# A change to a kernel

A Trainium2 kernel in Tile for eight cores. Each change is traced through the code before it is run; then its result is given, and at the end why.

## The inputs

From the reference program:

~~~python
D_MODEL = 1024
BATCH = 1
SEQ = 1024
DEPTH = 1
A_WIDTH = D_MODEL // 2
A_HEAD = 64
A_HEADS = A_WIDTH // A_HEAD
A_DECAY_RANK = 64
A_ICLR_RANK = 64
A_GATE_RANK = 128
GN_EPS = 64e-5
B_WIDTH = D_MODEL // 2
B_BLOCKS = 8
B_BLOCK = B_WIDTH // B_BLOCKS
CONV_WIDTH = 4
LRU_C = 8.0
IN_COLS = 3 * A_WIDTH + 2 * B_WIDTH + 2 * D_MODEL
N_GROUPS = 4
EXPERTS_PER_GROUP = 8
N_EXPERTS = N_GROUPS * EXPERTS_PER_GROUP
TOP_K = 2
D_EXPERT = 256
EPS = 1e-6
kernel_name = 'hybrid_rwkv7_rglru_hmoe_adaln'
~~~

## The kernel

This version passes the check below. Parts that the changes do not touch are left out, as marked.

~~~python
import math
from concourse import mybir
import concourse.bass as bass
from concourse.libnrt import PhysicalAddress
from concourse.replica_groups import get_dma_mask_from_physical, logical_to_physical_core_id
from concourse.kernels.custom_comms.mesh import tile_mesh_alltoall_device, tile_mesh_allgather_device
A = mybir.AluOpType
F = mybir.ActivationFunctionType
BF = mybir.dt.bfloat16
F32 = mybir.dt.float32
I32 = mybir.dt.int32
U32 = mybir.dt.uint32
# ... lines 13 to 276 stand in the diff
        "w0": c1, "a0": c1, "k_k": c1, "k_a": c1, "r_k": (None, ALLC, None), "lnx_g": c1, "lnx_b": c1,
        "conv_w": (None, None, None, ALLC), "conv_b": c1, "b_rgate": c1, "b_igate": c1, "lam": c1,
        "w2": (None, None, ALLC), "a2": (None, None, ALLC), "g2": (None, None, ALLC),
        "w_rgate": (None, ALLC, None, None), "w_igate": (None, ALLC, None, None),
    }
def kernel(tc, ins, outs):
    nc = tc.nc
    V, S, PE, PL, SY = nc.vector, nc.scalar, nc.tensor, nc.gpsimd, nc.sync
    pid = nc.partition_id()
    ins = {k: v[:] for k, v in ins.items()}
    outs = [o[:] for o in outs]
    with tc.sbuf_pool(name="sb", bufs=1) as sb, tc.psum_pool(name="ps", bufs=8) as pp:
        def T(name, shape, dt=F32):
            return sb.tile(shape, dt, name=name, tag=name, offset=OFFS[name])
        ps_n = [0]
        def PS(dt=F32):
            ps_n[0] += 1
            return pp.tile([128, 512 if dt == F32 else 1024], dt, name="ps%d" % ps_n[0], tag="ps")
        H = [slice(0, 64), slice(64, 128)]
        mm = PE.matmul
        with tc.manual_schedule():
# ... lines 298 to 307 left out
            vc = vec_tile("vc", [("c", 8)], SY)
            wa1 = T("wa1", [128, 8, 256], BF)
            wada = ins["w_ada"][0].rearrange("(k p) c -> p k c", p=128)
            S.dma_start(out=wa1[:], in_=wada[:, :, bass.ds(pid * 256, 256)])
            x_sb = T("x_sb", [128, 8, 1024], BF)
# ... lines 313 to 315 left out
            v1a = vec_tile("v1a", [("g_mix", 8), ("b_ada", 48), ("mu_wag", 24)], SY)
            xload(1)
            m1s = T("m1s", [128, 2])
            wv = ins["w_in"][0].rearrange("(k p) c -> p k c", p=128)
            win = T("win", [128, 8, 5, 64], BF)
            wl = T("wl", [128, 8, 256], BF)
# ... lines 322 to 332 left out
            onesf = T("onesf", [128, 128])
            PL.memset(onesf[:], 1.0)
            idf = T("idf", [128, 128])
            PL.affine_select(idf[:], onesf[:], [[-1, 128]], A.is_equal, 0.0, base=0, channel_multiplier=1)
            mhalf = T("mhalf", [128, 8])
            V.memset(mhalf[:], -0.5)
            eps = T("eps", [128, 4])
# ... lines 340 to 343 left out
            dg = T("dg", [128, 1025])
            V.memset(dg[:, 0:1], 0.0)
            xT = T("xT", [128, 8, 1025], BF)
            V.memset(xT[:, :, 0:1], 0.0)
            cur = T("cur", [128, 4, 516])
            V.memset(cur[0:64, :, 0:4], 0.0)
            idb = T("idb", [128, 128], BF)
# ... lines 351 to 356 left out
            vct = T("vct", [128, 8])
# ... lines 358 to 360 left out
            th_c = T("th_c", [128, 8])
            S.activation(th_c[:], vct[:], F.Tanh, scale=0.5)
            ca = T("ca", [128, 8])
            V.scalar_tensor_tensor(ca[:], th_c[:], 1.0, vct[:], A.add, A.mult)
            V.tensor_scalar(ca[:], ca[:], 0.5, None, A.mult)
            chl = T("chl", [128, 8, 2], BF)
            V.tensor_copy(chl[:, :, 0], ca[:])
            V.tensor_tensor(chl[:, :, 1], ca[:], chl[:, :, 0], A.subtract)
            def xtrans(i):
                pt = PS(BF)
# ... lines 371 to 373 left out
            ss = T("ss", [128, 8])
            sqs = T("sqs", [128, 1024])
            sqd = T("sqd", [128, 1024])
# ... lines 377 to 389 left out
            m1t = T("m1t", [128, 4])
# ... lines 391 to 393 left out
            m1g = T("m1g", [128, 8, 2])
            tile_mesh_allgather_device(tc, m1g[:], m1s[:], "R P F -> S P R F", replica_groups=G8)
            late_loads()
            lg = T("lg", [128, 8, 512], BF)
            lctx = tc.collective(replica_groups=G8, shared_outs=[lg[:]], sems=1)
            lcc = lctx.__enter__()
            v2 = T("v2", [18, 64], BF)
# ... lines 401 to 409 left out
            wa2 = T("wa2", [128, 8, 768], BF)
            SY.dma_start(out=wa2[:, :, 0:512], in_=wada[:, :, bass.ds(pid * 512 + 2048, 512)])
            SY.dma_start(out=wa2[:, :, 512:768], in_=ins["w_ada_f"].rearrange("(k p) c -> p k c", p=128)[:, :, bass.ds(pid * 256, 256)])
            wrg = T("wrg", [128, 2, 64], BF)
# ... lines 414 to 416 left out
            w2s = T("w2s", [128, 64], BF)
            SY.dma_start(out=w2s[0:64, :], in_=ins["w2"][0])
            SY.dma_start(out=w2s[64:128, :], in_=ins["a2"][0])
            g2s = T("g2s", [128, 64], BF)
            SY.dma_start(out=g2s[:], in_=ins["g2"][0])
            v1b = vec_tile("v1b", [("g_ffn", 8), ("g_final", 8), ("b_ada_f", 16)], SY)
            wgc = [T("wgc%d" % b, [128, 8, 512], BF) for b in range(4)]
            for b in range(4):
                SY.dma_start(out=wgc[b][:], in_=wv[:, :, 2560 + b * 512:2560 + (b + 1) * 512])
            blk = T("blk", [128, 128])
            PL.memset(blk[:], 0.0)
            PL.memset(blk[0:64, 0:64], 1.0)
# ... lines 429 to 457 stand in the diff
            pv1 = PS(BF)
            PE.transpose(pv1[:, 0:80], v1a[:], idb[0:80, 0:80])
            v1t = T("v1t", [128, 80])
            V.tensor_copy(v1t[:], pv1[:, 0:80])
            for i in range(4):
                xtrans(i)
# ... lines 464 to 476 stand in the diff
            s1 = T("s1", [128, 8])
            V.scalar_tensor_tensor(s1[:], mod1[:, 8:16], 1.0, VC("g_mix"), A.add, A.mult)
            b1hl = T("b1hl", [128, 8, 2], BF)
            V.tensor_copy(b1hl[:, :, 0], b1)
            V.tensor_tensor(b1hl[:, :, 1], b1, b1hl[:, :, 0], A.subtract)
            whi = T("whi", [128, 8, 320], BF)
            wlo = T("wlo", [128, 8, 320], BF)
            def wscale(k, lo, hi):
                wk = win[:, k, lo:hi, :].rearrange("p q c -> p (q c)")
                S.activation(whi[:, k, lo * 64:hi * 64], wk, F.Copy, scale=s1[:, k:k + 1])
                V.scalar_tensor_tensor(wlo[:, k, lo * 64:hi * 64], wk, s1[:, k:k + 1], whi[:, k, lo * 64:hi * 64], A.mult, A.subtract)
# ... lines 488 to 492 left out
            gb = T("gb", [128, 512])
# ... lines 494 to 508 left out
            def ev_mul(q, pq):
                V.tensor_tensor(cur[:, q, 4:516], pq[:], R[:], A.mult)
            def ev_bias(q):
                S.activation(cur[:, q, 4:516], cur[:, q, 4:516], F.Identity, bias=bias[:, q:q + 1])
            def ev_halo(q):
                V.tensor_copy(cur[64:128, q, 0:4], cur[0:64, q, 512:516])
            def evict(q, pq):
                ev_mul(q, pq)
                ev_bias(q)
                ev_halo(q)
# ... lines 519 to 523 left out
            lwF = T("lwF", [128, 8, 256])
            PL.tensor_copy(lwF[:, :, 0:128], wl[:, :, 0:128])
            PL.tensor_copy(lwF[:, :, 128:256], wl[:, :, 128:256])
            rs0 = T("rs0", [128, 8])
            V.tensor_scalar(rs0[:], ss[:], 1.0 / 1024, 1e-6, A.mult, A.add)
            rstd = T("rstd", [128, 8])
# ... lines 530 to 543 left out
            xo = T("xo", [128, 8, 129], BF)
            V.tensor_copy(xo[:], xT[:, :, bass.ds(pid * 128, 129)])
            R = T("R", [128, 512])
            V.tensor_copy(R[:], pR[:])
            Ro = T("Ro", [128, 129])
            V.tensor_copy(Ro[:], pRo[:, 0:129])
            ho = T("ho", [128, 8, 129])
# ... lines 551 to 597 left out
            cv = T("cv", [128, 18])
            V.tensor_copy(cv[:], pv2[:, 0:18])
            CV = lambda n, j=0: cv[:, c2[n] + j:c2[n] + j + 1]
            cx = T("cx", [128, 16])
# ... lines 602 to 604 left out
            mix = T("mix", [128, 3, 512])
            rr_, kk_, vv_ = mix[:, 0, :], mix[:, 1, :], mix[:, 2, :]
            tmqs = {}
            def mix_a(q):
                tmqs[q] = T("tmq%d" % q, [128, 512])
                S.activation(tmqs[q][:], cur[:, q, 4:516], F.Copy, scale=cx[:, q:q + 1])
            def mix_b(q):
                V.scalar_tensor_tensor(mix[:, q, :], cur[:, q, 3:515], CV("mu", q), tmqs[q][:], A.mult, A.add)
            def mixq(q):
                mix_a(q)
                mix_b(q)
            la = T("la", [128, 2, 128])
            lp = T("lp", [128, 2, 2, 128], BF)
# ... lines 618 to 627 left out
            lcc.remote_dma_broadcast_einops(lg[:], lp[:].rearrange("p a b c -> p (a b c)"), remote_sem=lcc.sems[0], repeat="R P F -> S P R F")
            lcc.wait_inc(lcc.sems[0], 16, acquire=[lg[:]])
            lctx.__exit__(None, None, None)
            lgv = lg[:].rearrange("p r (a b c) -> p r a b c", a=2, b=2)
# ... lines 632 to 635 left out
            sqk = T("sqk", [128, 512])
# ... lines 637 to 644 left out
            tl = T("tl", [128, 4])
# ... lines 646 to 652 left out
            lnk = T("lnk", [128, 512])
# ... lines 654 to 656 left out
            V.tensor_tensor(cx[:, 9:10], tl[:, 2:3], tl[:, 3:4], A.add)
            V.tensor_scalar(cx[:, 9:10], cx[:, 9:10], 4.0, None, A.mult)
            hhl = T("hhl", [128, 2, 8, 128], BF)
            V.tensor_copy(hhl[:, 0], ho[:, :, 1:129])
            V.tensor_tensor(hhl[:, 1], ho[:, :, 1:129], hhl[:, 0], A.subtract)
            kkn = T("kkn", [128, 512])
            V.scalar_tensor_tensor(kkn[:], kk_, CV("k_k"), lnk[:], A.mult, A.mult)
            pq2u = project_units(2)
            adv(pq2u, 4)
            evict(3, pq3)
            xc = T("xc", [128, 512])
# ... lines 668 to 677 stand in the diff
                    pgt = PS()
                    for j in range(4):
                        n = 0
                        for k in range(8):
                            for l in range(2):
                                mm(pgt[:, j * 128:(j + 1) * 128], wgc[b][:, k, j * 128:(j + 1) * 128], hhl[:, l, k, :], start=n == 0, stop=n == 15)
                                n += 1
                                if n % 4 == 0:
                                    gdone[b] = (pgt, b * 16 + j * 4 + n // 4)
                                    yield
            gdone = {}
            gu = gate_units()
            def fill(n):
                for _ in range(n):
                    next(gu, None)
            def gate_tanh(b):
                S.activation(tg[:, b * 4:b * 4 + 4, :].rearrange("p a t -> p (a t)"), gdone[b][0][:], F.Tanh, scale=0.5)
            pz, pa, pgg = PS(), PS(), PS()
            for h in range(2):
# ... lines 697 to 707 stand in the diff
            fl = lambda t: t[:].rearrange("p c t -> p (c t)")
            S.activation(fl(lw), pz[:], F.Tanh, scale=0.5, bias=cx[:, 3:4])
            ta = T("ta", [128, 512])
            S.activation(ta[:], pa[:], F.Tanh, scale=0.5, bias=cx[:, 4:5])
# ... lines 712 to 717 stand in the diff
            S.activation(Pi[:], Sc[:], F.Exp, scale=CW)
            S.activation(Pm[:, :, 1:65], Sc[:], F.Exp, scale=-CW)
            gat = T("gat", [128, 512])
            S.copy(gat[:], pgg[:])
            c8 = lambda ap: ap.rearrange("p (c t) -> p c t", c=8)
            kf = T("kf", [128, 512])
# ... lines 724 to 731 stand in the diff
            V.tensor_tensor(ar[:, :, 0, :], c8(kkn[:]), Pm[:, :, 0:64], A.mult)
# ... lines 733 to 739 stand in the diff
            brt = T("brt", [1, 36], BF)
            SY.dma_start(out=brt[:, 0:4], in_=ins["b_rg"])
            SY.dma_start(out=brt[:, 4:36], in_=ins["b_re"])
            hall = nc.dram_tensor("hall", [1024, 1024], BF)
            ybuf = nc.dram_tensor("ybuf", [1024, 1024], BF)
            zer = T("zer", [128, 1024], BF)
            def prod(width, lhs, rhs):
                nb = (8 * width) // 512
                ts = [PS() for _ in range(nb)]
                per = 512 // width
                for c in range(8):
                    for h in range(2):
                        mm(ts[c // per][H[h], (c % per) * width:(c % per + 1) * width], lhs(c, h), rhs(c, h), start=True, stop=True)
                return ts
            bt_l = lambda c, h: bt_[H[h], c, :]
            kt_l = lambda c, h: kt_[H[h], c, :]
            ar_l = lambda c, h: ar[H[h], c, :, :].rearrange("p a t -> p (a t)")
            a_l = lambda c, h: ar[H[h], c, 0, :]
            idh = lambda c, h: idf[H[h], H[h]]
            nidh = lambda c, h: nid[H[h], H[h]]
# ... lines 760 to 816 stand in the diff
            PL.tensor_copy(brf[:], brt[:])
            PL.memset(zer[:], 0.0)
            SY.dma_start(out=ybuf[:].rearrange("(r p) d -> p r d", p=128), in_=zer[:].unsqueeze(1).to_broadcast([128, 8, 1024]))
            onesb = T("onesb", [128, 128], BF)
            PL.memset(onesb[:], 1.0)
            ustr = T("ustr", [128, 128], BF)
            PL.affine_select(ustr[:], onesb[:], [[1, 128]], A.is_gt, 0.0, base=0, channel_multiplier=-1)
            PL.tensor_tensor(ustr[:], ustr[:], onesb[:], A.subtract)
            thr = T("thr", [128, 7])
            PL.iota(thr[:], [[128, 7]], base=128, channel_multiplier=0, allow_small_or_imprecise_dtypes=True)
            io11 = T("io11", [128, 11])
            PL.iota(io11[:], [[128, 11]], base=1, channel_multiplier=0, allow_small_or_imprecise_dtypes=True)
            io128 = T("io128", [128, 128])
            PL.iota(io128[:], [[1, 128]], base=0, channel_multiplier=0, allow_small_or_imprecise_dtypes=True)
            io20 = T("io20", [128, 20])
            PL.iota(io20[:], [[1, 20]], base=0, channel_multiplier=0, allow_small_or_imprecise_dtypes=True)
            vid = T("vid", [128, 8, 2])
            PL.iota(vid[:, :, 0], [[0, 8]], base=0, channel_multiplier=1, allow_small_or_imprecise_dtypes=True)
            PL.iota(vid[:, :, 1], [[128, 8]], base=-4096, channel_multiplier=0, allow_small_or_imprecise_dtypes=True)
            j128 = T("j128", [128, 4, 8])
            PL.iota(j128[:], [[128, 4], [0, 8]], base=1, channel_multiplier=0, allow_small_or_imprecise_dtypes=True)
            jofs = T("jofs", [128, 4])
            PL.iota(jofs[:], [[128, 4]], base=-384, channel_multiplier=0, allow_small_or_imprecise_dtypes=True)
            m018 = T("m018", [128, 4, 8])
            PL.memset(m018[:], 1.0)
            PL.memset(m018[:, :, 0:1], 0.0)
            NX = 5
            xgs = [T("xg%d" % i, [128, 1024], BF) for i in range(NX)]
            for t in xgs:
# ... lines 846 to 851 stand in the diff
            S.activation(ti[:], pg[1][:], F.Tanh, scale=0.5, bias=cx[:, 8:9])
            sv = T("sv", [128, 512])
            V.tensor_scalar(sv[:], tr[:], cx[:, 9:10], cx[:, 9:10], A.mult, A.add)
            V.scalar_tensor_tensor(ti[:], ti[:], 1.0, xc2[:], A.add, A.mult)
            tsv = tr
            S.activation(tsv[:], sv[:], F.Tanh)
            av = T("av", [128, 512])
            S.activation(av[:], sv[:], F.Exp, scale=-1.0)
# ... lines 860 to 922 stand in the diff
                    px = PS()
                    for j in range(4):
                        sel = idb[0:48, j0 + b * 4 + j:j0 + b * 4 + j + 1].to_broadcast([48, 128])
                        mm(px[:, j * 128:(j + 1) * 128], sel, mt[:, 0, :], start=True, stop=dt == BF)
                        if dt == F32:
                            mm(px[:, j * 128:(j + 1) * 128], sel, mt[:, 1, :], start=False, stop=True)
                    S.copy(t[:, b * 512:(b + 1) * 512], px[:])
                return t
            M = T("M", [128, 8, 128])
            fill(2)
            pM = prod(128, sq(T6t), sq(X))
            for b in range(2):
                (S.copy if b else V.tensor_copy)(M[:, b * 4:b * 4 + 4, :], pM[b][:].rearrange("p (c t) -> p c t", c=4))
# ... lines 936 to 941 stand in the diff
                p = PS()
                for c in range(8):
                    for h in range(2):
                        o = p[H[h], c * 64:(c + 1) * 64]
                        mm(o, l1(c, h), r1(c, h), start=True, stop=False)
                        mm(o, l2(c, h), r2(c, h), start=False, stop=True)
                return p
            Psi = T("Psi", [128, 8, 128])
            PL.memset(Psi[:], 0.0)
            V.tensor_tensor(Psi[:, :, 64:128], p8(prod2(sq(Bt), m2_l, sq(Kt), sq(Vt))), Pm[:, :, 64:65].to_broadcast([128, 8, 64]), A.mult)
            rkk = T("rkk", [128, 512])
            V.scalar_tensor_tensor(rkk[:], rr_, CV("r_k"), k2[:], A.mult, A.mult)
            W = tt("W")
            V.tensor_tensor(W[:], p8(prod(64, m1_l, sq(Arb))[0]), ar[:, :, 1, :], A.add)
            Y0 = T("Y0", [128, 512])
            S.copy(Y0[:], prod2(m2_l, sq(Arb), sq(Vt), sq(Ark))[:])
            ysd = T("ysd", [128, 8, 2, 128], BF)
            def ysplit(src, dp, h, lo_eng):
                d = ysd[H[dp], h * 4:h * 4 + 4, :, :]
                s4 = src[H[h], :].rearrange("p (r t) -> p r t", r=4)
                S.copy(d[:, :, 0, :], s4)
                if h == dp:
                    V.tensor_tensor(d[:, :, 1, :], s4, d[:, :, 0, :], A.subtract)
                else:
                    f = T("sh%d%d" % (dp, h), [128, 512])
                    S.copy(f[H[dp], :], src[H[h], :])
# ... lines 968 to 974 stand in the diff
            V.tensor_copy(St[:, 0, 0:64], id2[:])
            pG = PS()
            pY = PS()
            bon = T("bon", [128, 512])
            gg = T("gg", [128, 512])
            gbn = T("gbn", [128, 512])
            Gs = T("Gs", [128, 512])
            H8 = T("H8", [128, 64])
            for c in range(8):
                pc = PS()
# ... lines 985 to 1008 left out
            Y = T("Y", [128, 512])
# ... lines 1010 to 1012 left out
            yb = T("yb", [128, 512])
            V.tensor_tensor(yb[:], hb[:], gl[:], A.mult)
            fill(4)
            ysq = T("ysq", [128, 512])
# ... lines 1017 to 1021 left out
            v1u = T("v1u", [128, 32])
            V.tensor_copy(v1u[:], pvb[:, 0:32])
            mod2 = T("mod2", [128, 48])
# ... lines 1025 to 1031 left out
            mt = T("mt", [48, 2, 128], BF)
# ... lines 1033 to 1037 left out
            mm(pvr[:], blk[:], ysq[:], start=True, stop=True)
            lv = T("lv", [128, 512])
            S.activation(lv[:], pvr[:], F.Ln, scale=1.0 / 64, bias=eps[:, 2:3])
            S.activation(lv[:], lv[:], F.Exp, scale=-0.5)
            S.preload_act_table_set("exp_and_others")
            V.tensor_tensor(yc[:], yc[:], lv[:], A.mult)
            ya = T("ya", [128, 512])
            V.tensor_tensor(ya[:], yc[:], gbn[:], A.add)
            ysplit(ya, 0, 1, None)
            ysplit(ya, 0, 0, None)
# ... lines 1048 to 1054 stand in the diff
            PL.tensor_tensor(wrs[:], wrf[:], mod2[:, 16:24].unsqueeze(2).to_broadcast([128, 8, 36]), A.mult)
            prb = PS()
            for k in range(8):
                mm(prb[:, 0:36], mod2[:, 8 + k:9 + k].to_broadcast([128, 128]), wrf[:, k, :], start=k == 0, stop=False)
            mm(prb[:, 0:36], onesf[0:1, :], brf[:], start=False, stop=True)
            rbias = T("rbias", [128, 36])
            V.tensor_copy(rbias[:], prb[:, 0:36])
            S.preload_act_table_set("natural_log_exp_and_others")
            mgg = T("mg", [128, 2, 8, 128])
            mg, mgb = mgg[:, 0], mgg[:, 1]
            mhl = T("mhl", [128, 2, 8, 128], BF)
# ... lines 1066 to 1083 left out
            x1t = T("x1t", [128, 1024])
# ... lines 1085 to 1093 left out
            sq2 = T("sq2", [128, 1024])
            fs = T("fs", [128, 8])
# ... lines 1096 to 1117 left out
            lm = T("lm", [128, 32])
# ... lines 1119 to 1123 left out
            b2row = bcast("b2row", 8, BF)
            s2row = bcast("s2row", 16, BF)
# ... lines 1126 to 1178 left out
            tile_f = T("tile_f", [128, 8])
# ... lines 1180 to 1301 left out
            with tc.collective(replica_groups=G8, shared_outs=[ev[:]], sems=2) as cc:
                for n in range(2):
                    for arm in tc.SwitchCoreId([mybir.EngineType.Pool], n=128):
                        r, ph = route(arm)
                        if r:
                            to = PhysicalAddress.from_phys(ph(0), node_id=arm.node_id_4)
                            for m in ((0, 1) if n == 0 else ()):
                                cc.remote_dma(ev[:, m, r - 1, :], fo[m][:], remote_sem=cc.sems[m], pid=to.pnc, routing_id=to.rid,
                                              dma_engine_mask=get_dma_mask_from_physical(ph(r), ph(0)))
                        else:
                            total = sum(bin(get_dma_mask_from_physical(ph(q), ph(0))).count("1") for q in range(1, 8))
                            if n == 0:
                                cc.wait_entry_barrier(synchronizes=[ev[:]])
                            cc.wait_inc(cc.sems[n], total, acquire=[ev[:, n]])
# ... lines 1316 to 1318 left out
~~~

## The check

Each version is built for the chip and then run in the instruction-level simulator with its race detector on. The run must end, and the outputs must be finite and agree with the reference within bounds. A version can fail by a data race, a semaphore race, a deadlock, NaN or inf, wrong values, a read of memory that it has not written, or a refusal by the build. The simulator fills memory that was never written with NaN and refuses most reads of bytes that still belong to an earlier tile. Tile gives a tile its slot at its first write; tiles of one tag take their slots in the order in which the code first writes them, while other ready work may be reordered; a deadlock over slots is found when the kernel is built.

## Change 1, to the kernel above

~~~diff
--- before.py
+++ after.py
@@ -13,264 +13,259 @@
 ALLC = ("core_a", "core_b", "hbm")
 G8 = [list(range(8))]
 CW = 0.5 * math.exp(-0.5)
-OFFS = {'Aak': 20512,
- 'Arb': 166944,
- 'Ark': 168992,
- 'Bt': 177184,
- 'FT': 171040,
- 'Gs': 140288,
- 'H8': 88576,
- 'Kt': 179232,
+OFFS = {'Aak': 129024,
+ 'Arb': 177824,
+ 'Ark': 188064,
+ 'Bt': 192160,
+ 'FT': 174624,
+ 'Gs': 170528,
+ 'H8': 188064,
+ 'Kt': 186016,
  'Lh': 32768,
- 'M': 129024,
- 'N': 148480,
- 'No32': 162848,
- 'No64': 164896,
- 'Nt': 160800,
- 'Pa': 195616,
- 'Pb': 160800,
- 'Pi': 61536,
- 'Pm': 150528,
- 'Psi': 146432,
- 'Q0': 193568,
- 'Q1': 197664,
- 'Q2': 171040,
- 'Qt0': 195616,
- 'Qt1': 199712,
- 'Qt2': 146432,
- 'R': 146432,
- 'Ro': 30816,
- 'Sc': 28736,
- 'St': 81920,
- 'T1': 171040,
- 'T1t': 173088,
- 'T2': 201760,
- 'T3': 160800,
- 'T4': 173088,
- 'T5': 148480,
- 'T5t': 197664,
- 'T6t': 162848,
- 'Tt2': 148480,
- 'Tt3': 129024,
- 'Tt4': 193568,
- 'Vt': 175136,
- 'W': 86528,
- 'X': 142336,
- 'Y': 152608,
- 'Y0': 158752,
- 'ar': 138240,
- 'av': 131072,
- 'b16': 81504,
- 'b1hl': 127136,
- 'b2row': 36864,
- 'b32': 142336,
- 'bb': 28736,
- 'bias': 211104,
- 'blk': 208032,
- 'bon': 129024,
- 'bq': 146432,
- 'brf': 210336,
- 'brt': 25216,
- 'bt0': 62304,
- 'bt1': 62816,
- 'bt_': 53344,
- 'btmp': 28992,
- 'bu0': 62560,
- 'bu1': 63072,
+ 'M': 139264,
+ 'Ntf': 131072,
+ 'P16': 2048,
+ 'P32': 145408,
+ 'P4': 2048,
+ 'P64': 196256,
+ 'P8': 10240,
+ 'Pi': 36928,
+ 'Pm': 168448,
+ 'Psi': 129024,
+ 'R': 147456,
+ 'Ro': 14400,
+ 'Sc': 8192,
+ 'St': 163840,
+ 'T1': 6144,
+ 'T16': 157696,
+ 'T1t': 8192,
+ 'T32': 181920,
+ 'T4': 36928,
+ 'T8': 6144,
+ 'Tt16': 139264,
+ 'Tt32': 165888,
+ 'Tt4': 0,
+ 'Tt64': 183968,
+ 'Tt8': 8192,
+ 'Vt': 170528,
+ 'W': 161792,
+ 'X': 161792,
+ 'Y': 186016,
+ 'Y0': 183968,
+ 'ar': 133120,
+ 'av': 165888,
+ 'b1hl': 95584,
+ 'b2row': 38912,
+ 'bb': 6144,
+ 'bias': 203424,
+ 'blk': 198304,
+ 'bon': 177824,
+ 'bq': 131072,
+ 'brf': 203040,
+ 'brt': 41600,
+ 'bt_': 12288,
+ 'btmp': 12576,
  'c4': 44032,
- 'ca': 37216,
- 'cen': 133632,
- 'chl': 181280,
- 'csum': 38912,
- 'cur': 45088,
- 'cv': 210752,
- 'cwa': 43008,
- 'cws': 50240,
- 'cwt': 44288,
- 'cwv': 44160,
- 'cx': 31808,
- 'dg': 114688,
- 'dl': 20544,
+ 'ca': 20736,
+ 'cen': 199328,
+ 'chl': 154880,
+ 'csum': 36864,
+ 'cur': 28672,
+ 'cv': 202336,
+ 'cwa': 40960,
+ 'cws': 66688,
+ 'cwt': 44160,
+ 'cwv': 44032,
+ 'cx': 203360,
+ 'dg': 80992,
+ 'dl': 80992,
  'eg': 36864,
- 'eid': 38912,
- 'eidi': 50304,
- 'eps': 211072,
- 'ev': 16384,
- 'fo0': 38912,
- 'fo1': 39936,
- 'fs': 102400,
+ 'eid': 34912,
+ 'eidi': 66560,
+ 'eps': 203008,
+ 'ev': 0,
+ 'fo0': 35840,
+ 'fo1': 34816,
+ 'fs': 87328,
  'fsq': 30720,
- 'g1row': 126976,
+ 'g1row': 116736,
  'g2row': 32768,
- 'g2s': 143744,
- 'gat': 154656,
- 'gb': 152608,
- 'gbn': 138240,
+ 'g2s': 140416,
+ 'gat': 190112,
+ 'gb': 194208,
+ 'gbn': 135168,
  'gbs': 33184,
- 'gc': 36960,
- 'ge': 36864,
+ 'gc': 36000,
+ 'ge': 34816,
  'gf': 33152,
- 'gg': 131072,
- 'gl': 156704,
- 'gq': 32896,
- 'h2b': 40960,
+ 'gg': 133120,
+ 'gl': 159744,
+ 'gq': 32768,
+ 'h2b': 41984,
  'h2t': 32768,
- 'hb': 203808,
- 'heT0': 49152,
- 'heT1': 49664,
- 'hhl': 134144,
- 'hin': 211200,
- 'ho': 16416,
- 'id2': 209376,
- 'idb': 208864,
- 'idf': 207520,
- 'idx': 50176,
- 'io11': 210944,
- 'io128': 133120,
- 'io20': 210848,
- 'j128': 210496,
- 'jofs': 211168,
- 'k2': 156704,
- 'kf': 18464,
- 'kkn': 22592,
- 'kt_': 18464,
- 'la': 26688,
- 'lane': 35968,
- 'lg': 53344,
- 'lm': 44032,
- 'lnb': 160800,
- 'lnk': 20544,
- 'lp': 30784,
+ 'hb': 181920,
+ 'heT0': 66048,
+ 'heT1': 65536,
+ 'hhl': 149504,
+ 'hin': 167936,
+ 'ho': 8192,
+ 'id2': 201440,
+ 'idb': 201952,
+ 'idf': 200160,
+ 'idx': 66624,
+ 'io11': 203456,
+ 'io128': 198816,
+ 'io20': 203264,
+ 'j128': 202208,
+ 'jofs': 203552,
+ 'k2': 159744,
+ 'kf': 2048,
+ 'kkn': 0,
+ 'kt_': 14336,
+ 'la': 4096,
+ 'lane': 36032,
+ 'lg': 68704,
+ 'lm': 44288,
+ 'lnb': 196256,
+ 'lnk': 38976,
+ 'lp': 12320,
  'lt': 40960,
- 'lv': 86016,
- 'lw': 18464,
- 'lwF': 61536,
- 'm01': 140288,
- 'm018': 210624,
- 'm1g': 63328,
- 'm1s': 61792,
- 'm1t': 36896,
- 'm2g': 210144,
- 'm2s': 65536,
- 'm2t': 4096,
- 'm4': 44288,
- 'mNb': 142592,
- 'mT32': 143104,
- 'mT64': 143360,
- 'mTR': 80480,
- 'mTb': 142848,
- 'mg': 81920,
- 'mhalf': 81888,
- 'mhl': 90112,
- 'minc': 81248,
- 'mix': 122880,
- 'mk': 138240,
- 'mlow': 61792,
- 'mod1': 127008,
- 'mod2': 140288,
- 'mt': 133632,
- 'mup': 62048,
- 'nid': 79968,
+ 'lv': 83968,
+ 'lw': 2048,
+ 'lwF': 129024,
+ 'm01': 137216,
+ 'm018': 202880,
+ 'm1g': 43584,
+ 'm1s': 42048,
+ 'm1t': 20480,
+ 'm2g': 202432,
+ 'm2s': 49152,
+ 'm2t': 0,
+ 'm4': 44160,
+ 'mL16': 43328,
+ 'mL2': 139904,
+ 'mL32': 42304,
+ 'mL4': 43072,
+ 'mL8': 42048,
+ 'mP16': 153600,
+ 'mP32': 154368,
+ 'mP4': 139648,
+ 'mP64': 167936,
+ 'mP8': 139264,
+ 'mT2': 140160,
+ 'mg': 100352,
+ 'mhalf': 95712,
+ 'mhl': 108544,
+ 'minc': 154624,
+ 'mix': 81920,
+ 'mk': 93312,
+ 'mlow': 42816,
+ 'mod1': 95488,
+ 'mod2': 158208,
+ 'mt': 157696,
+ 'mup': 145408,
+ 'negs': 42304,
+ 'nid': 153856,
  'oh': 32768,
- 'onesb': 209632,
- 'onesf': 207008,
+ 'onesb': 202624,
+ 'onesf': 200672,
  'pab': 32768,
- 'rbias': 131072,
- 'rcv': 0,
- 'rkk': 160800,
- 'rs0': 127168,
- 'rstd': 127200,
+ 'rbias': 87168,
+ 'rcv': 14336,
+ 'rkk': 157696,
+ 'rs0': 95616,
+ 'rstd': 95648,
  'rt': 44416,
  'rv': 34816,
- 's1': 127104,
- 's2row': 38912,
- 'sc_': 32768,
- 'sdat': 35712,
- 'sfrow': 36864,
- 'sge': 32896,
- 'sh01': 131072,
- 'sh10': 83968,
- 'shrow': 34816,
- 'slot': 33024,
- 'sq2': 98304,
- 'sqd': 134144,
- 'sqk': 22592,
- 'sqs': 122912,
- 'ss': 127072,
- 'ssum': 35712,
- 'sv': 2048,
+ 's1': 95680,
+ 's2row': 36864,
+ 'sc_': 33024,
+ 'sdat': 35520,
+ 'sfrow': 40960,
+ 'sge': 32768,
+ 'sh01': 129024,
+ 'sh10': 86016,
+ 'shrow': 36864,
+ 'slot': 32896,
+ 'sq2': 81920,
+ 'sqd': 85120,
+ 'sqk': 2048,
+ 'sqs': 76896,
+ 'ss': 95552,
+ 'ssum': 35520,
+ 'sv': 129024,
  't8': 44480,
- 'ta': 24640,
- 'tg': 114688,
- 'th0': 47104,
+ 'ta': 10240,
+ 'tg': 88064,
+ 'th0': 45056,
  'th1': 48128,
- 'th_c': 37184,
- 'thr': 211136,
- 'ti': 129024,
- 'tile_f': 36000,
- 'tl': 27712,
- 'tmq0': 24640,
- 'tmq1': 20544,
- 'tmq2': 22560,
- 'toh': 35520,
- 'tr': 0,
- 'ustr': 209888,
- 'v1a': 61536,
- 'v1b': 209120,
- 'v1t': 208544,
- 'v1u': 88064,
- 'v2': 81760,
- 'v2d': 28736,
+ 'th_c': 20768,
+ 'thr': 203520,
+ 'ti': 145408,
+ 'tile_f': 35968,
+ 'tl': 7168,
+ 'tmq0': 5120,
+ 'tmq1': 0,
+ 'tmq2': 12288,
+ 'toh': 35712,
+ 'tr': 157696,
+ 'ustr': 201184,
+ 'v1a': 42560,
+ 'v1b': 201696,
+ 'v1t': 199840,
+ 'v1u': 129024,
+ 'v2': 95360,
+ 'v2d': 12320,
  'vals': 35904,
- 'vc': 36896,
- 'vct': 37152,
- 'vid': 211008,
+ 'vc': 20480,
+ 'vct': 20800,
+ 'vid': 203200,
  'w13': 0,
- 'w2a': 65536,
- 'w2s': 143616,
- 'wa1': 32800,
- 'wa2': 32800,
- 'wgc0': 81920,
- 'wgc1': 90112,
- 'wgc2': 98304,
- 'wgc3': 106496,
- 'whi': 74848,
- 'win': 69728,
- 'wl': 118816,
- 'wlo': 129024,
- 'wout': 49152,
- 'wrf': 205856,
- 'wrg': 80992,
- 'wrs': 138240,
- 'wrt': 24640,
+ 'w2a': 49152,
+ 'w2s': 139520,
+ 'wa1': 16384,
+ 'wa2': 16384,
+ 'wgc0': 112640,
+ 'wgc1': 96256,
+ 'wgc2': 104448,
+ 'wgc3': 120832,
+ 'whi': 63584,
+ 'win': 36928,
+ 'wl': 89216,
+ 'wlo': 42048,
+ 'wout': 65536,
+ 'wrf': 176672,
+ 'wrg': 168192,
+ 'wrs': 86016,
+ 'wrt': 41024,
  'x1T': 32768,
- 'x1t': 94208,
- 'xT': 0,
- 'x_sb': 16416,
- 'xc': 24640,
- 'xc2': 26688,
- 'xch': 16416,
- 'xg0': 181280,
- 'xg1': 183328,
- 'xg2': 185376,
- 'xg3': 187424,
- 'xg4': 189472,
- 'xgT0': 38912,
- 'xgT1': 40960,
- 'xm0': 24640,
- 'xm1': 114688,
- 'xm2': 118784,
- 'xo': 28736,
- 'xown': 191520,
- 'ya': 88064,
- 'yb': 162848,
+ 'x1t': 96256,
+ 'xT': 47168,
+ 'x_sb': 0,
+ 'xc': 4096,
+ 'xc2': 174624,
+ 'xch': 141312,
+ 'xg0': 172576,
+ 'xg1': 147456,
+ 'xg2': 179872,
+ 'xg3': 137216,
+ 'xg4': 155648,
+ 'xgT0': 46080,
+ 'xgT1': 38912,
+ 'xm0': 0,
+ 'xm1': 4096,
+ 'xm2': 76896,
+ 'xo': 12320,
+ 'xown': 153600,
+ 'ya': 131072,
+ 'yb': 139264,
  'yc': 81920,
- 'yrv': 122880,
- 'ysd': 142336,
- 'ysq': 164896,
- 'yt0': 43008,
- 'yt1': 45056,
- 'zer': 158752}
+ 'yrv': 112640,
+ 'ysd': 143360,
+ 'ysq': 141312,
+ 'yt0': 34816,
+ 'yt1': 43008,
+ 'zer': 143360}
 def input_shard_spec():
     c1 = (None, ALLC)
     return {
@@ -429,29 +424,27 @@
             PL.memset(blk[64:128, 64:128], 1.0)
             nid = T("nid", [128, 128])
             id2 = T("id2", [128, 64])
+            negs = T("negs", [128, 64])
+            PL.memset(negs[:], -1.0)
             mlow = T("mlow", [128, 64])
             mup = T("mup", [128, 64])
             minc = T("minc", [128, 64])
             for h in range(2):
-                PL.affine_select(mlow[H[h], :], onesf[H[h], 0:64], [[-1, 64]], A.is_gt, 0.0, base=0, channel_multiplier=1)
-                PL.affine_select(mup[H[h], :], onesf[H[h], 0:64], [[1, 64]], A.is_gt, 0.0, base=0, channel_multiplier=-1)
+                PL.affine_select(mlow[H[h], :], negs[H[h], :], [[-1, 64]], A.is_gt, 0.0, base=0, channel_multiplier=1)
+                PL.affine_select(mup[H[h], :], negs[H[h], :], [[1, 64]], A.is_gt, 0.0, base=0, channel_multiplier=-1)
                 PL.affine_select(minc[H[h], :], onesf[H[h], 0:64], [[1, 64]], A.is_ge, 0.0, base=0, channel_multiplier=-1)
-            b16 = T("b16", [128, 4, 16])
-            b32 = T("b32", [128, 2, 32])
+            mL = {64: mlow}
+            for k in (2, 4, 8, 16, 32):
+                mL[k] = T("mL%d" % k, [128, 64])
+                for h in range(2):
+                    PL.affine_select(mL[k][H[h], :].rearrange("p (a b) -> p a b", b=k), mlow[H[h], :].rearrange("p (a b) -> p a b", b=k), [[k, 64 // k], [0, k]], A.is_ge, 0.0, base=k - 1, channel_multiplier=-1)
+            mT2 = T("mT2", [128, 64])
             for h in range(2):
-                t1 = T("bt%d" % h, [128, 4, 16])
-                PL.affine_select(t1[H[h], :, :], onesf[H[h], 0:64].rearrange("p (a b) -> p a b", a=4), [[-16, 4], [0, 16]], A.is_ge, 0.0, base=0, channel_multiplier=1)
-                PL.affine_select(b16[H[h], :, :], t1[H[h], :, :], [[16, 4], [0, 16]], A.is_ge, 0.0, base=15, channel_multiplier=-1)
-                t2 = T("bu%d" % h, [128, 2, 32])
-                PL.affine_select(t2[H[h], :, :], onesf[H[h], 0:64].rearrange("p (a b) -> p a b", a=2), [[-32, 2], [0, 32]], A.is_ge, 0.0, base=0, channel_multiplier=1)
-                PL.affine_select(b32[H[h], :, :], t2[H[h], :, :], [[32, 2], [0, 32]], A.is_ge, 0.0, base=31, channel_multiplier=-1)
-            b16f = b16[:].rearrange("p a b -> p (a b)")
-            b32f = b32[:].rearrange("p a b -> p (a b)")
-            mNb = T("mNb", [128, 64])
-            mTb = T("mTb", [128, 64])
-            mT32 = T("mT32", [128, 64])
-            mT64 = T("mT64", [128, 64])
-            mTR = T("mTR", [128, 2, 64])
+                PL.affine_select(mT2[H[h], :].rearrange("p (a b) -> p a b", b=2), mup[H[h], :].rearrange("p (a b) -> p a b", b=2), [[-2, 32], [0, 2]], A.is_ge, 0.0, base=0, channel_multiplier=1)
+            mP = {}
+            for k in (64, 32, 16, 8, 4):
+                mP[k] = T("mP%d" % k, [128, 64])
+                PL.tensor_tensor(mP[k][:], mL[k][:], mL[k // 2][:], A.subtract)
             m01 = T("m01", [128, 8, 64])
             PL.memset(m01[:], 1.0)
             PL.memset(m01[:, :, 0:1], 0.0)
@@ -464,13 +457,6 @@
             V.tensor_scalar(nid[:], idf[:], -1.0, None, A.mult)
             V.tensor_copy(id2[0:64, :], idf[0:64, 0:64])
             V.tensor_copy(id2[64:128, :], idf[64:128, 64:128])
-            V.scalar_tensor_tensor(mNb[:], mlow[:], -1.0, b16f, A.mult, A.mult)
-            V.scalar_tensor_tensor(mTb[:], mup[:], -1.0, b16f, A.mult, A.mult)
-            V.scalar_tensor_tensor(mT32[:], mup[:], -1.0, b32f, A.mult, A.mult)
-            V.scalar_tensor_tensor(mT64[:], mup[:], -1.0, mT32[:], A.mult, A.subtract)
-            V.tensor_tensor(mT32[:], mT32[:], mTb[:], A.subtract)
-            V.tensor_scalar(mTR[:, 0, :], mup[:], -1.0, None, A.mult)
-            V.tensor_copy(mTR[:, 1, :], minc[:])
             mod1 = T("mod1", [128, 16])
             V.tensor_tensor(mod1[:], m1g[:].rearrange("p r f -> p (r f)"), VCA("b_ada", 0, 16), A.add)
             b1 = mod1[:, 0:8]
@@ -668,10 +654,7 @@
             xc2 = T("xc2", [128, 512])
             V.tensor_scalar(xc[:], cur[:, 3, 4:516], CV("conv", 3), CV("conv_b"), A.mult, A.add)
             V.scalar_tensor_tensor(xc2[:], cur[:, 3, 3:515], CV("conv", 2), xc[:], A.mult, A.add)
-            V.scalar_tensor_tensor(xc[:], cur[:, 3, 2:514], CV("conv", 1), xc2[:], A.mult, A.add)
-            V.scalar_tensor_tensor(xc2[:], cur[:, 3, 1:513], CV("conv", 0), xc[:], A.mult, A.add)
             xch = T("xch", [128, 2, 512], BF)
-            S.copy(xch[:, 0, :], xc2[:])
             tg = T("tg", [128, 16, 128])
             def gate_units():
                 for b in range(4):
@@ -697,11 +680,10 @@
                 for l in range(2):
                     rr = slice(h * 4, h * 4 + 4)
                     mm(pz[H[h], :], w2s[0:64, :], lgv[0:64, rr, l, 0, :], start=l == 0, stop=l == 1)
-            for h in range(2):
-                for l in range(2):
-                    rr = slice(h * 4, h * 4 + 4)
-                    mm(pa[H[h], :], w2s[64:128, :], lgv[64:128, rr, l, 0, :], start=l == 0, stop=l == 1)
-                    mm(pgg[H[h], :], g2s[:], lgv[:, rr, l, 1, :], start=l == 0, stop=l == 1)
+            for pt, wt, a, lo, hi in ((pa, w2s, 0, 64, 128), (pgg, g2s, 1, 0, 128)):
+                for h in range(2):
+                    for l in range(2):
+                        mm(pt[H[h], :], wt[lo:hi, :], lgv[lo:hi, h * 4:h * 4 + 4, l, a, :], start=l == 0, stop=l == 1)
             pq2 = adv(pq2u, 4)
             pq4u = project_units(4)
             lw = T("lw", [128, 8, 64])
@@ -712,6 +694,8 @@
             V.tensor_scalar(lw[:], lw[:], 1.0, None, A.add)
             Sc = T("Sc", [128, 8, 64])
             V.tensor_tensor_scan(fl(Sc), m01[:].rearrange("p c t -> p (c t)"), fl(lw), 0.0, A.mult, A.add)
+            bb = T("bb", [128, 512])
+            V.scalar_tensor_tensor(bb[:], ta[:], 1.0, kkn[:], A.add, A.mult)
             Pm = T("Pm", [128, 8, 65])
             V.memset(Pm[:, :, 0:1], 1.0)
             Pi = T("Pi", [128, 8, 64])
@@ -724,8 +708,6 @@
             PL.tensor_scalar(kf[:], ta[:], cx[:, 5:6], cx[:, 6:7], A.mult, A.add)
             k2 = T("k2", [128, 512])
             PL.tensor_tensor(k2[:], kk_, kf[:], A.mult)
-            bb = T("bb", [128, 512])
-            V.scalar_tensor_tensor(bb[:], ta[:], 1.0, kkn[:], A.add, A.mult)
             bt_ = T("bt_", [128, 8, 64])
             V.scalar_tensor_tensor(bt_[:], c8(bb[:]), 0.5, Pi[:], A.mult, A.mult)
             ar = T("ar", [128, 8, 2, 64])
@@ -733,7 +715,6 @@
             V.tensor_tensor(ar[:, :, 1, :], c8(rr_), Pm[:, :, 1:65], A.mult)
             kt_ = T("kt_", [128, 8, 64])
             V.tensor_tensor(kt_[:], c8(k2[:]), Pi[:], A.mult)
-            V.tensor_tensor(xch[:, 1, :], xc2[:], xch[:, 0, :], A.subtract)
             wrt = T("wrt", [128, 8, 36], BF)
             SY.dma_start(out=wrt[:, :, 0:4], in_=ins["w_rg"][0].rearrange("(k p) c -> p k c", p=128))
             SY.dma_start(out=wrt[:, :, 4:36], in_=ins["w_re"][0].rearrange("(k p) c -> p k c", p=128))
@@ -760,57 +741,72 @@
             m8 = lambda m: m[:].unsqueeze(1).to_broadcast([128, 8, 64])
             p8 = lambda p: p[:].rearrange("p (c t) -> p c t", c=8)
             sq = lambda t: (lambda c, h: t[H[h], c, :])
+            def tt(name):
+                return T(name, [128, 8, 64])
+            m4 = lambda m: m[:].unsqueeze(1).to_broadcast([128, 4, 64])
+            B4 = [slice(0, 4), slice(4, 8)]
             pN = prod(64, a_l, bt_l)[0]
-            N = T("N", [128, 8, 64])
-            V.tensor_tensor(N[:], p8(pN), m8(mNb), A.mult)
             pTR = prod(128, bt_l, ar_l)
-            Nt = T("Nt", [128, 8, 64])
-            No32 = T("No32", [128, 8, 64])
-            No64 = T("No64", [128, 8, 64])
-            Arb = T("Arb", [128, 8, 64])
-            Aak = T("Aak", [128, 8, 64])
-            Ark = T("Ark", [128, 8, 64])
-            m4 = lambda m: m[:].unsqueeze(1).to_broadcast([128, 4, 64])
+            pTRv = [p[:].rearrange("p (c a t) -> p c a t", c=4, a=2) for p in pTR]
+            T1, T1t, Ntf, Arb = tt("T1"), tt("T1t"), tt("Ntf"), tt("Arb")
+            V.tensor_tensor(T1[:], p8(pN), m8(mL[2]), A.mult)
+            V.tensor_tensor(T1[:], T1[:], m8(id2), A.add)
             for b in range(2):
-                p4 = pTR[b][:].rearrange("p (c a t) -> p c a t", c=4, a=2)
-                V.tensor_tensor(Nt[:, b * 4:b * 4 + 4, :], p4[:, :, 0, :], m4(mTb), A.mult)
-                V.tensor_tensor(No32[:, b * 4:b * 4 + 4, :], p4[:, :, 0, :], m4(mT32), A.mult)
-                V.tensor_tensor(No64[:, b * 4:b * 4 + 4, :], p4[:, :, 0, :], m4(mT64), A.mult)
-                V.tensor_tensor(Arb[:, b * 4:b * 4 + 4, :], p4[:, :, 1, :], m4(minc), A.mult)
-            T1 = T("T1", [128, 8, 64])
-            T1t = T("T1t", [128, 8, 64])
-            V.tensor_tensor(T1[:], N[:], m8(id2), A.add)
-            V.tensor_tensor(T1t[:], Nt[:], m8(id2), A.add)
+                S.copy(Ntf[:, B4[b], :], pTRv[b][:, :, 0, :])
+            for b in range(2):
+                V.tensor_tensor(T1t[:, B4[b], :], pTRv[b][:, :, 0, :], m4(mT2), A.mult)
+            V.tensor_tensor(T1t[:], T1t[:], m8(id2), A.add)
             pKR = prod(128, kt_l, ar_l)
-            mneg = mTR[:, 0, :]
-            for b in range(2):
-                p4 = pKR[b][:].rearrange("p (c a t) -> p c a t", c=4, a=2)
-                V.tensor_tensor(Aak[:, b * 4:b * 4 + 4, :], p4[:, :, 0, :], mneg.unsqueeze(1).to_broadcast([128, 4, 64]), A.mult)
-                V.tensor_tensor(Ark[:, b * 4:b * 4 + 4, :], p4[:, :, 1, :], m4(minc), A.mult)
-            Vt = T("Vt", [128, 8, 64])
-            Bt = T("Bt", [128, 8, 64])
-            Kt = T("Kt", [128, 8, 64])
+            pKRv = [p[:].rearrange("p (c a t) -> p c a t", c=4, a=2) for p in pKR]
+            Aak, Ark = tt("Aak"), tt("Ark")
+            Vt, Bt, Kt = tt("Vt"), tt("Bt"), tt("Kt")
             X = T("X", [128, 8, 128])
             v8 = vv_.rearrange("p (c t) -> p c t", c=8)
+            def lev_p(k, Tc):
+                P = tt("P%d" % k)
+                V.tensor_tensor(P[:], p8(prod(64, sq(Ntf), sq(Tc))[0]), m8(mP[k]), A.mult)
+                return P
+            def lev_t(k, P, Tc, Tt):
+                Tn = Tc
+                if k < 64:
+                    Tn = tt("T%d" % k)
+                    V.tensor_tensor(Tn[:], p8(prod(64, sq(Tt), sq(P))[0]), Tc[:], A.add)
+                Ttn = tt("Tt%d" % k)
+                V.tensor_tensor(Ttn[:], p8(prod(64, sq(P), sq(Tt))[0]), Tt[:], A.add)
+                return Tn, Ttn
+            Tc, Tt = T1, T1t
+            P = lev_p(4, Tc)
+            for b in range(2):
+                V.tensor_tensor(Arb[:, B4[b], :], pTRv[b][:, :, 1, :], m4(minc), A.mult)
             S.copy(Bt[:], p8(prod(64, bt_l, idh)[0]))
+            Tc, Tt = lev_t(4, P, Tc, Tt)
+            P = lev_p(8, Tc)
+            ev_mul(2, pq2)
+            ev_bias(2)
             S.copy(Kt[:], p8(prod(64, kt_l, idh)[0]))
+            ev_halo(2)
+            mix_a(2)
+            Tc, Tt = lev_t(8, P, Tc, Tt)
+            for b in range(2):
+                V.tensor_tensor(Aak[:, B4[b], :], pKRv[b][:, :, 0, :], m4(mup), A.mult)
+            P = lev_p(16, Tc)
+            mix_b(2)
             S.copy(X[:, :, 0:64], p8(prod(64, a_l, nidh)[0]))
-            evict(2, pq2)
-            mixq(2)
+            for b in range(2):
+                V.tensor_tensor(Ark[:, B4[b], :], pKRv[b][:, :, 1, :], m4(minc), A.mult)
             pq4 = adv(pq4u, 8)
+            Tc, Tt = lev_t(16, P, Tc, Tt)
+            V.scalar_tensor_tensor(xc[:], cur[:, 3, 2:514], CV("conv", 1), xc2[:], A.mult, A.add)
+            V.scalar_tensor_tensor(xc2[:], cur[:, 3, 1:513], CV("conv", 0), xc[:], A.mult, A.add)
+            P = lev_p(32, Tc)
             V.tensor_tensor(gb[:], pq4[:], R[:], A.mult)
-            fill(4)
+            S.copy(xch[:, 0, :], xc2[:])
+            V.tensor_tensor(xch[:, 1, :], xc2[:], xch[:, 0, :], A.subtract)
             S.copy(Vt[:], p8(prod(64, lambda c, h: v8[H[h], c, :], idh)[0]))
-            pg = [PS(), PS()]
-            for j in range(2):
-                for h in range(2):
-                    for l in range(2):
-                        mm(pg[j][H[h], :], wrg[H[h], j, :], xch[H[h], l, :], start=l == 0, stop=l == 1)
             pm2 = PS()
             for i in range(6):
                 for k in range(8):
                     mm(pm2[:, 2 * i:2 * i + 2], wa2[:, k, i * 128:(i + 1) * 128], chl[:, k, :], start=k == 0, stop=k == 7)
-            S.copy(X[:, :, 64:128], p8(prod(64, sq(Aak), sq(Vt))[0]))
             wrf = T("wrf", [128, 8, 36])
             PL.tensor_copy(wrf[:], wrt[:])
             brf = T("brf", [1, 36])
@@ -846,6 +842,35 @@
                 PL.memset(t[:], 0.0)
             cen = T("cen", [128, 128])
             V.scalar_tensor_tensor(cen[:], blk[:], -1.0 / 64, idf[:], A.mult, A.add)
+            m2t = T("m2t", [128, 12])
+            V.tensor_copy(m2t[:], pm2[:, 0:12])
+            m2v = m2t[:].rearrange("p (a b) -> p a b", b=2)
+            m2s = T("m2s", [128, 6])
+            V.tensor_tensor(m2s[:], m2v[:, :, 0], m2v[:, :, 1], A.add)
+            m2g = T("m2g", [128, 8, 6])
+            tile_mesh_allgather_device(tc, m2g[:], m2s[:], "R P F -> S P R F", replica_groups=G8)
+            pab = T("pab", [128, 8, 1024], BF)
+            SY.dma_start(out=pab[0:64, :, :], in_=ins["p_a"][0].rearrange("(r c) d -> c r d", c=64))
+            SY.dma_start(out=pab[64:128, :, :], in_=ins["p_b"][0].rearrange("(r c) d -> c r d", c=64))
+            wout = T("wout", [128, 8, 1024], BF)
+            SY.dma_start(out=wout[:], in_=ins["w_out"][0].rearrange("(k p) c -> p k c", p=128))
+            w13 = T("w13", [128, 4, 8, 512], BF)
+            w2a = T("w2a", [128, 4, 2, 1024], BF)
+            for j in range(4):
+                SY.dma_start(out=w13[:, j, :, 0:256], in_=ins["w1e"][0][bass.ds(pid + 8 * j, 1)].rearrange("o (k p) f -> p (o k) f", p=128))
+                SY.dma_start(out=w13[:, j, :, 256:512], in_=ins["w3e"][0][bass.ds(pid + 8 * j, 1)].rearrange("o (k p) f -> p (o k) f", p=128))
+                SY.dma_start(out=w2a[:, j], in_=ins["w2e"][0][bass.ds(pid + 8 * j, 1)].rearrange("o (k p) f -> p (o k) f", p=128))
+            xown = T("xown", [128, 1024], BF)
+            SY.dma_start(out=xown[:], in_=ins["x"][0, bass.ds(pid * 128, 128), :])
+            Tc, Tt = lev_t(32, P, Tc, Tt)
+            pg = [PS(), PS()]
+            for j in range(2):
+                for h in range(2):
+                    for l in range(2):
+                        mm(pg[j][H[h], :], wrg[H[h], j, :], xch[H[h], l, :], start=l == 0, stop=l == 1)
+            P = lev_p(64, Tc)
+            S.copy(X[:, :, 64:128], p8(prod(64, sq(Aak), sq(Vt))[0]))
+            _, T6t = lev_t(64, P, Tc, Tt)
             tr = T("tr", [128, 512])
             ti = T("ti", [128, 512])
             S.activation(tr[:], pg[0][:], F.Tanh, scale=0.5, bias=cx[:, 7:8])
@@ -860,63 +885,6 @@
             bq = T("bq", [128, 512])
             V.tensor_tensor(bq[:], av[:], av[:], A.mult)
             V.scalar_tensor_tensor(bq[:], bq[:], 1.0, tsv[:], A.add, A.mult)
-            m2t = T("m2t", [128, 12])
-            V.tensor_copy(m2t[:], pm2[:, 0:12])
-            m2v = m2t[:].rearrange("p (a b) -> p a b", b=2)
-            m2s = T("m2s", [128, 6])
-            V.tensor_tensor(m2s[:], m2v[:, :, 0], m2v[:, :, 1], A.add)
-            m2g = T("m2g", [128, 8, 6])
-            tile_mesh_allgather_device(tc, m2g[:], m2s[:], "R P F -> S P R F", replica_groups=G8)
-            fill(4)
-            pab = T("pab", [128, 8, 1024], BF)
-            SY.dma_start(out=pab[0:64, :, :], in_=ins["p_a"][0].rearrange("(r c) d -> c r d", c=64))
-            SY.dma_start(out=pab[64:128, :, :], in_=ins["p_b"][0].rearrange("(r c) d -> c r d", c=64))
-            wout = T("wout", [128, 8, 1024], BF)
-            SY.dma_start(out=wout[:], in_=ins["w_out"][0].rearrange("(k p) c -> p k c", p=128))
-            w13 = T("w13", [128, 4, 8, 512], BF)
-            w2a = T("w2a", [128, 4, 2, 1024], BF)
-            for j in range(4):
-                SY.dma_start(out=w13[:, j, :, 0:256], in_=ins["w1e"][0][bass.ds(pid + 8 * j, 1)].rearrange("o (k p) f -> p (o k) f", p=128))
-                SY.dma_start(out=w13[:, j, :, 256:512], in_=ins["w3e"][0][bass.ds(pid + 8 * j, 1)].rearrange("o (k p) f -> p (o k) f", p=128))
-                SY.dma_start(out=w2a[:, j], in_=ins["w2e"][0][bass.ds(pid + 8 * j, 1)].rearrange("o (k p) f -> p (o k) f", p=128))
-            xown = T("xown", [128, 1024], BF)
-            SY.dma_start(out=xown[:], in_=ins["x"][0, bass.ds(pid * 128, 128), :])
-            def tt(name):
-                return T(name, [128, 8, 64])
-            Q, Qt, Tc, Tt = N, Nt, T1, T1t
-            for j in range(4):
-                if j < 3:
-                    Q2, Q2t = tt("Q%d" % j), tt("Qt%d" % j)
-                    S.copy(Q2[:], p8(prod(64, sq(Qt), sq(Q))[0]))
-                    S.copy(Q2t[:], p8(prod(64, sq(Q), sq(Qt))[0]))
-                if j:
-                    Tn, Ttn = tt("T%d" % (j + 1)), tt("Tt%d" % (j + 1))
-                    V.tensor_tensor(Tn[:], p8(prod(64, sq(Qt), sq(Tc))[0]), Tc[:], A.add)
-                    V.tensor_tensor(Ttn[:], p8(prod(64, sq(Q), sq(Tt))[0]), Tt[:], A.add)
-                    Tc, Tt = Tn, Ttn
-                if j == 1:
-                    lnb = T("lnb", [128, 512])
-                    S.preload_act_table_set("natural_log_exp_and_others")
-                    S.activation(lnb[:], bq[:], F.Ln, bias=eps[:, 1:2])
-                    S.activation(lnb[:], lnb[:], F.Exp, scale=0.5)
-                    V.scalar_tensor_tensor(ti[:], ti[:], 0.5, lnb[:], A.mult, A.mult)
-                    hb = T("hb", [128, 512])
-                    V.tensor_tensor_scan(hb[0:64, :], av[0:64, :], ti[0:64, :], 0.0, A.mult, A.add)
-                    hin = T("hin", [128, 1])
-                    V.tensor_copy(hin[64:128, :], hb[0:64, 511:512])
-                    V.tensor_tensor_scan(hb[64:128, :], av[64:128, :], ti[64:128, :], hin[64:128, :], A.mult, A.add)
-                Q, Qt = Q2, Q2t
-            Pa = tt("Pa")
-            S.copy(Pa[:], p8(prod(64, sq(No32), sq(Tc))[0]))
-            T5, T5t = tt("T5"), tt("T5t")
-            fill(2)
-            V.tensor_tensor(T5[:], p8(prod(64, sq(Tt), sq(Pa))[0]), Tc[:], A.add)
-            V.tensor_tensor(T5t[:], p8(prod(64, sq(Pa), sq(Tt))[0]), Tt[:], A.add)
-            Pb = tt("Pb")
-            S.copy(Pb[:], p8(prod(64, sq(No64), sq(T5))[0]))
-            fill(2)
-            T6t = tt("T6t")
-            V.tensor_tensor(T6t[:], p8(prod(64, sq(Pb), sq(T5t))[0]), T5t[:], A.add)
             def bcast(name, j0, dt):
                 t = T(name, [128, 1024], dt)
                 for b in range(2):
@@ -936,6 +904,16 @@
             fill(2)
             m1_l = lambda c, h: M[H[h], c, 0:64]
             m2_l = lambda c, h: M[H[h], c, 64:128]
+            lnb = T("lnb", [128, 512])
+            S.preload_act_table_set("natural_log_exp_and_others")
+            S.activation(lnb[:], bq[:], F.Ln, bias=eps[:, 1:2])
+            S.activation(lnb[:], lnb[:], F.Exp, scale=0.5)
+            V.scalar_tensor_tensor(ti[:], ti[:], 0.5, lnb[:], A.mult, A.mult)
+            hb = T("hb", [128, 512])
+            V.tensor_tensor_scan(hb[0:64, :], av[0:64, :], ti[0:64, :], 0.0, A.mult, A.add)
+            hin = T("hin", [128, 1])
+            V.tensor_copy(hin[64:128, :], hb[0:64, 511:512])
+            V.tensor_tensor_scan(hb[64:128, :], av[64:128, :], ti[64:128, :], hin[64:128, :], A.mult, A.add)
             FT = tt("FT")
             V.tensor_tensor(FT[:], p8(prod(64, m1_l, sq(Bt))[0]), m8(id2), A.add)
             def prod2(l1, r1, l2, r2):
@@ -968,7 +946,6 @@
                     V.tensor_tensor(d[:, :, 1, :], f[H[dp], :].rearrange("p (r t) -> p r t", r=4), d[:, :, 0, :], A.subtract)
             gl = T("gl", [128, 512])
             S.activation(gl[:], gb[:], F.Gelu_apprx_tanh, bias=bias[:, 4:5])
-            gate_tanh(0)
             S.preload_act_table_set("natural_log_exp_and_others")
             St = T("St", [128, 9, 128])
             V.memset(St[:, 0, :], 0.0)
@@ -1048,7 +1025,7 @@
             yrv = T("yrv", [128, 8, 256], BF)
             tile_mesh_alltoall_device(tc, yrv[:], ysd[:].rearrange("p r a t -> p r (a t)"), replica_groups=G8)
             fill(64)
-            for b in range(1, 4):
+            for b in range(4):
                 gate_tanh(b)
             g1row = bcast("g1row", 0, F32)
             wrs = T("wrs", [128, 8, 36])
~~~

### Trace

1. Hunks in order.
 - OFFS: every SBUF address moves.
 - Masks: `negs` added; `mlow`/`mup` become -1; `mL2`..`mL32`, `mT2`, `mP4`..`mP64` replace `b16`, `b32`, `mNb`, `mTb`, `mT32`, `mT64`, `mTR`.
 - V mask operations are dropped after `id2`.
 - The last two conv taps and the `xch` writes move later.
 - The `pa`/`pgg` matmuls are regrouped, and `bb` moves up.
 - The Q/T squaring chain becomes `lev_p`/`lev_t`, with eviction of q=2, conv, `gb` and `pm2` woven in.
 - The m2 allgather and weight DMAs move before `lev_t(32,...)`; `pg` moves after it.
 - The `lnb`/`hb` block moves after `M`.
 - `fill` calls are removed, and `gate_tanh(0)` joins the final loop.

2. Mask signs. `mlow` selects from `negs`, so it is -1 strictly below the diagonal; `mup` is -1 strictly above. The old `mneg` was `mup` times -1, so `m4(mup)` on `Aak` gives the same product. `mL[k]` keeps `k*a + k-1 - p >= 0`. For k=2, a=0, rows 0 and 1 stay; for k=32, a=1, rows to 63 stay. With strict lower this is the part inside k-blocks. `mT2` keeps `p >= 2a` of the strict upper part: inside 2-blocks. The channel index restarts per half, as the `mlow` calls with base=0 require.

3. Does `mP` find all keys? k=64 uses `mL[64]=mlow` and `mL[32]`; k=4 uses `mL[4]`, `mL[2]`. All exist. Each is -1 on exactly the lower-left half-block of a k-block.

4. The algebra. `prod(64, a_l, bt_l)` gives a_t·b_s, and `Ntf` is its unmasked transpose. `prod(64, sq(Ntf), sq(Tc))` is Ntf.T @ Tc, raw N times Tc. Tc is block diagonal at k/2, so the masked lower-left block is N21·T11 with -1 applied. `lev_t` gives Tt.T @ P = T·P, added to T: the block inverse of I-N. `Ttn` adds P.T @ Tt, its transpose. k=2 starts with I+N, exact; 4, 8, 16, 32, 64 complete it. At k=64 only `Ttn` is needed; `_` discards `Tn`.

5. Can unmasked N bring inf or NaN? `lw` after +1 lies in (0,2), so a 64-step sum stays under 128. CW is about 0.303, so the exponent stays under 39 and the factor near 1e17. The upper raw entries stay finite in fp32. Multiplied by exact zeros of Tc they give zero, and the columns that the mask keeps use only lower entries. No overflow follows.

6. New mask addresses. `negs` at 42304..42560 shares bytes with `mL32` at 42304. `mL32` is the last of its loop, and both reads of `negs` precede it in the h loop. `mL8` 42048..42304 follows `m1s`, read by the earlier allgather. `v1a` at 42560 ends by 42816, where `mlow` begins. `wlo` is 8*320*2=5120 bytes, 42048..47168, over `mlow`, `mL4`, `mL8`, `mL16`, `mL32`, `m1g`: their last reads are the `mP` subtractions and `mod1`, both before `wscale`. `mL2` at 139904, needed by `T1`, lies outside.

7. Low-memory reuse in the chain.
 - `kkn` 0..2048 is read by `bb` and `ar` before `Tt4` at 0.
 - `kf`/`P4`/`P16` share 2048: `k2` reads `kf` first, `lev_t(4)` reads `P4` before `lev_p(16)`.
 - `bb`/`T1`/`T8` share 6144: `bt_` reads `bb`; `lev_t(4)` is T1's last use, `lev_t(8)` writes T8.
 - `Sc`/`T1t`/`Tt8` share 8192 in the same order.
 - `tmq2` at 12288 replaces `bt_` after the `Bt` product.
 - `T4` at 36928 replaces `Pi` after `kt_`.

8. Early weight DMAs. `w13` covers 0..32768. After it the code reads `T16` 157696, `Tt16` 139264, `P32` 145408, `Ntf` 131072, `T32` 181920, `Aak` 129024, `Vt` 170528, `xch` 141312, `xc2` 174624: none inside. `wa2` and `chl` were read for `pm2`; `m2t` at 0 was read for `m2s`. `pab` 32768..49152 overlies `cur`, `wrt`, `brt`: the conv taps now precede it, and `wrf`/`brf` copies precede it. `xown` 153600..155648 overlies `mP16`, `nid`, `mP32`, `minc`, `chl`; `lev_p(32)`, the `X` product, `Ark` and `pm2` all stand above. Tile's dependencies order the DMA after them.

9. Is `mup` lost to `P32` at 145408? `Aak` is masked before `lev_p(16)`, and `lev_p(32)` writes later. Closed.

10. Later overlays. `tr` takes 157696 after T16's use; `ti` takes `P32`. `M` 139264..143360 overlies `Tt16` and `xch`, read by `lev_t(32)` and `pg`. `Psi` overlies `bq`, which the moved `lnb` has read. `St` 163840..168448 overlies `X`, `av`, `hin`, `wrg`; `pM` and both `hb` scans precede it. `hb` overlies `T32` after `lev_t(64)`. `Y0` follows `Tt64`'s use in `pM`. `hhl` 149504..153600 stays intact between R/`xg1` and `xown` until the last fill.

11. q=2: `ev_mul`, `ev_bias`, `ev_halo`, `mix_a`, `mix_b` run in dependency order, before `Vt` reads `vv_`. `xc2` holds the two-tap partial until the second pair, and `xch` is formed after it.

12. PSUM slots. At the peak of the first levels: `pq2`, two `pTR`, two `pKR`, one or two products: at most 7 of 8. `pTR` ends at `Arb`, `pKR` at `Ark`, then `pq4`, `pm2` and a product. S and V both read `pTR` banks, where the Trainium skill says reads of one bank and quadrant by two engines collide; the Tile bank tracker serializes same-bank pairs within a tensor. Vector operands have one PSUM source each, and Pool's new operands are all SBUF. `prod` uses start and stop in every matmul, so cleared bits harm no accumulation.

13. The gates. Visible fills before the move fall from 16 to 4, so `gate_tanh(0)` could no longer run where it stood; it now follows `fill(64)`, where all 64 units are done. Up to four `pgt` are held. Could that starve the scan? `pG`, `pY`, `pc` plus two or three gates fit, but fills in lines 985 to 1008 are not shown.

14. Does `yrv` (112640..116736) overlie `wgc0` (112640..120832) while gate 0 still needs it? Visible fills before the alltoall are 2+2+4=8 of gate 0's 16; if gate 0 is done by then, the other eight come from the omitted lines of the scan. This stays open; the printed lines show no violation. `g1row` comes after `fill(64)`.

15. The `pa`/`pgg` regrouping keeps start and stop per half and separate banks. The highest tile ends below 204 KiB, under the former top.

16. Forecast: the algebra and the printed lifetimes hold. The riskiest new access is the early `w13`/`pab`/`xown` load over chain temporaries, closed by `P = lev_p(32, Tc)` and the moved conv taps standing above it. What remains is `yrv` over `wgc0`, where the omitted fills are not seen. A pass is expected.

Verdict before the run: it passes the check (chance of passing: 79 in 100).

### Result

The version passed the check.

## Why change 1 passed

A near version read memory that it had not written, or went out of bounds:

~~~text
concourse.bass_interp.WorkerFailure: Worker process crashed during simulation: 5 (exit code 1), 7 (exit code 1), 8 (exit code 1)
Worker 5 raised RuntimeError: Attempt to read data for psum tensor ps54_1483 (id: 54) accessed memory that's potentially conflicting with
- ps40_1110 (line 289, id: 40)
(The other workers' errors are in this exception's `raised`, and on stderr.)
~~~

From that version to this one:

~~~diff
--- before.py
+++ after.py
@@ -947,5 +947,4 @@
             gl = T("gl", [128, 512])
             S.activation(gl[:], gb[:], F.Gelu_apprx_tanh, bias=bias[:, 4:5])
-            gate_tanh(0)
             S.preload_act_table_set("natural_log_exp_and_others")
             St = T("St", [128, 9, 128])
@@ -1027,5 +1026,5 @@
             tile_mesh_alltoall_device(tc, yrv[:], ysd[:].rearrange("p r a t -> p r (a t)"), replica_groups=G8)
             fill(64)
-            for b in range(1, 4):
+            for b in range(4):
                 gate_tanh(b)
             g1row = bcast("g1row", 0, F32)
~~~

The easiest break is `gate_tanh(0)`. It reads all 512 columns of `gdone[0][0]`, but `gate_units` writes them only as `fill` advances it: four yields per `j`, so 16 units per gate. In the kernel before the change, six calls, `fill(4)`, `fill(4)` and four `fill(2)`, stood before `gate_tanh(0)`, exactly 16. The change drops four of them. Only the two `fill(2)` around `pM` remain, giving 4 units: 64 matmuls in all are due, and just the 16 of `j = 0`, columns 0 to 127, are issued. Columns 128 to 511 would still belong to the slot's earlier tile.

The near version keeps `gate_tanh(0)` in that place, and its run refuses a PSUM read: "ps54_1483" conflicts with "ps40_1110". The message does not say which tiles these are; ps54 is likely gate 0's `pgt` and ps40 the slot's former holder. The differing lines touch nothing else. This version runs `for b in range(4)` after `fill(64)`, which finishes all 64 units before any tanh.

The deciding rule comes from the message and the stated check: most reads of bytes that still belong to an earlier tile are refused. Neither version's behaviour on a chip was run.

The trace in hindsight. Step 13 decided it: "Visible fills before the move fall from 16 to 4", with the tanh now after `fill(64)`. It did not go on to the columns left unwritten (128 to 511). One step proves false: step 1 says that every SBUF address moves, but the diff leaves several as they were, among them `Lh`, `c4`, `pab`, `w13` and `yc`; the verdict did not rest on it. The spans checked agree: `wlo` 42048..47168, `St` 163840..168448, `yrv` 112640..116736. Steps 13 and 14 left the scan's slots and `yrv` over `wgc0` to omitted lines; the pass settles both.

To carry over. When filler calls that advance a generator of matmuls are removed, recount the units issued before each read of its PSUM tile: all the columns that the read covers must be written first, here all 512, so 16 units before `gate_tanh(0)`.
